# A change to a kernel

A Trainium2 kernel in raw Bass. Each change is traced through the code before it is run; then its result is given, and at the end why.

## The inputs

From the reference program:

~~~python
D_MODEL = 1024
BATCH = 1
SEQ = 256
DEPTH = 1
ATT_HEAD_DIM = 128
ATT_HEADS = 8
ATT_WIDTH = ATT_HEADS * ATT_HEAD_DIM
MOBA_BLOCK = 256
MOBA_TOPK = 3
MOBA_QCHUNK = 64
REL_BUCKETS = 32
REL_MAX_DIST = 2048
MLSTM_HEADS = 4
MLSTM_WIDTH = D_MODEL
MLSTM_HEAD_DIM = MLSTM_WIDTH // MLSTM_HEADS
MLSTM_CHUNK = 64
QKV_BLOCK = 4
CONV_WIDTH = 4
MIX_WIDTH = ATT_WIDTH + MLSTM_WIDTH
IN_COLS = 4 * ATT_WIDTH + 2 * MLSTM_WIDTH
RMS_EPS = 1e-6
LN_EPS = 1e-5
_first_inputs = first_inputs
_narrow_inputs = first_inputs
CHUNK = 64
Q_BLOCK = 128
HEAD_DIM = 64
N_DIFF_HEADS = 4
N_SB_HEADS = 8
DIFF_WIDTH = N_DIFF_HEADS * 2 * HEAD_DIM
SB_WIDTH = N_SB_HEADS * HEAD_DIM
MIX_WIDTH_2 = DIFF_WIDTH + SB_WIDTH
IN_WIDTH = 3 * MIX_WIDTH_2
D_FF = 4 * D_MODEL
ROPE_THETA = 10000.0
NORM_EPS = 1e-6
N_MOD = 6
DEPTH_3 = 2
MEM_LEN = 256
MEM_HEADS = 4
MEM_WIDTH = MEM_HEADS * HEAD_DIM
MIX_WIDTH_3 = D_MODEL
CONV_CH = MIX_WIDTH_3 - MEM_WIDTH
CONV_WIDTH_3 = 31
SWA_Q_HEADS = 12
WINDOW = 128
def setup_inputs(seed=0):
    out = dict(first_inputs(seed))
    for name, value in second_inputs(seed + 1).items():
        if name != "x":
            out[name + "_2"] = value
    for name, value in third_inputs(seed + 2).items():
        if name != "x":
            out[name + "_3"] = value
    return out
def setup_inputs(seed=0):
    import zlib
    import numpy as np
    out = dict(_drawn_inputs(seed))
    spreads = {}
    factors = {'mix_norm_g_2': 6.391,
     'lambda_q1_2': 3.499,
     'lambda_k1_2': 3.386,
     'lambda_k2_2': 3.326,
     'diff_subln_g_2': 3.196,
     'ffn_norm_g_2': 3.861,
     'mem_norm_g_3': 2.861,
     'mem_k_norm_g_3': 4.863,
     'cv_memq_norm_g_3': 5.591,
     'sw_k_norm_g_3': 2.979,
     'sw_memq_norm_g_3': 6.935}
    for name, (base, spread) in spreads.items():
        noise = np.random.default_rng([zlib.crc32(name.encode()), seed]).standard_normal(out[name].shape)
        drawn = base * np.exp(spread * noise) if base else spread * noise
        out[name] = jnp.asarray(drawn.astype(out[name].dtype))
    for name, factor in factors.items():
        out[name] = (out[name] * factor).astype(out[name].dtype)
    return out
~~~

## The kernel

This version passes the check below. Parts that the changes do not touch are left out, as marked.

~~~python
from contextlib import ExitStack
import numpy as np
import concourse.bass as bass
from concourse import mybir
F32 = mybir.dt.float32
F32R = mybir.dt.float32r
I32 = mybir.dt.int32
ALU = mybir.AluOpType
ACT = mybir.ActivationFunctionType
AX = mybir.AxisListType.X
P = 128
S = 256
NT = S // P
D = 1024
KC = D // P
# ... lines 16 to 20 left out
CONV, CONVW = 768, 31
# ... lines 22 to 42 left out
FFN = {"ff": ffn_order(("ff1",), "ff2", FF2 // 256), "dn": ffn_order(("gate", "up"), "down", FFD // 256)}
# ... lines 44 to 46 left out
SPLIT_SLOTS = 3
# ... lines 48 to 99 left out
    at, out, n = {}, [], 0
    for k, a in parts.items():
        at[k] = (n, n + a.shape[1])
# ... lines 103 to 107 left out
        self.name, self.sem, self.val, self.base = name, sem, val, base
# ... lines 109 to 128 left out
    def sig(self, name, *key, by=1):
        self.n[name] = self.n.get(name, 0) + by
        self.seen[(name,) + key] = self.n[name]
        return Signal(name, self.sem(name), self.value(name, self.n[name]), self.n[name])
    def at(self, name, *key):
        v = self.known.seen[(name,) + key] if self.known else 1
        return self.sem(name), self.value(name, v)
# ... lines 136 to 143 left out
    def bank(self, *key):
        return self.number(*key) % 4
    def fill(self, pe, *key):
        n = self.n
        self.seen[key] = n
        self.n += 1
        if n >= 4:
            name = f"drained{n % 4}"
            pe.wait_ge(self.c.sem(name), self.c.value(name, n // 4))
        return n % 4
# ... lines 154 to 158 left out
    def full(self, *key):
        n = self.number(*key)
        name = f"filled{n % 4}"
        return self.c.sem(name), self.c.value(name, n // 4 + 1)
    def free(self, *key):
        n = self.number(*key)
        name = f"drained{n % 4}"
        self.c.n[name] = max(self.c.n.get(name, 0), n // 4 + 1)
        return Signal(name, self.c.sem(name), self.c.value(name, n // 4 + 1), n // 4 + 1)
    def emptied(self, *key):
        n = self.number(*key)
        name = f"drained{n % 4}"
        return self.c.sem(name), self.c.value(name, n // 4 + 1)
# ... lines 172 to 175 left out
    def free(self, key, signal):
        n = self.number[key]
        self.freed[n] = (signal.name, signal.base)
# ... lines 179 to 204 left out
def program(nc, A, out, const_at, known=None, upto=9):
    c = Count(known[0] if known else None)
    J = Jobs(c, known[1] if known else None)
    W = Stream(c, known[2] if known else None)
    ctx = ExitStack()
    with ctx:
        c.make = lambda name: ctx.enter_context(nc.semaphore(name))
# ... lines 212 to 217 left out
        def C(name, n=0):
            a, b = const_at[name]
            v = consts[:, a:b]
            return v.rearrange("p (a b) -> p a b", a=n) if n else v
        ident, ones = C("ident"), C("ones")
        ring = sb("ring", RING, PIECE)
        xres = sb("xres", NT, D)
        nrm = sb("nrm", NT, D)
        wide = sb("wide", D)
        vcol = sb("vcol", 4, P)
        st = sb("st", 64)
# ... lines 229 to 231 left out
        aT = sb("aT", 512)
# ... lines 233 to 245 left out
        modc = sb("modc", 32)
# ... lines 247 to 252 left out
        with ExitStack() as phase:
            def sa(name, *shape):
                return phase.enter_context(nc.sbuf_tensor(name, [P, *shape], F32))
# ... lines 256 to 261 left out
        with ExitStack() as phase:
            def sp_(name, *shape, dt=F32R):
                return phase.enter_context(nc.sbuf_tensor(name, [P, *shape], dt))
# ... lines 265 to 271 left out
        with ExitStack() as phase:
            def se(name, *shape, dt=F32):
                return phase.enter_context(nc.sbuf_tensor(name, [P, *shape], dt))
            w_hi, w_lo = se("w_hi", SPLITS, PIECE // 2, dt=F32R), se("w_lo", SPLITS, PIECE // 2, dt=F32R)
            with ExitStack() as inner:
                def sf(name, *shape, dt=F32R):
                    return inner.enter_context(nc.sbuf_tensor(name, [P, *shape], dt))
# ... lines 279 to 284 left out
            eact = se("eact", 2, 512)
# ... lines 286 to 291 stand in the diff
            v = arena[:, unit * 1024 + off:unit * 1024 + off + n]
# ... lines 293 to 304 left out
        mix2 = U(12, 8, S)
        dlogit = U(9, 6, 512)
        gm, gf = U(15, D), U(14, D)
# ... lines 308 to 355 left out
        def vec(name, i=0):
            g, r = vat[name]
            if name == "cv_dw_w_3" and i >= 96:
                g, r, i = 3, 0, i - 96
            return vcol[:, g, r + i:r + i + 1]
# ... lines 361 to 474 left out
        def _(pe):
# ... lines 476 to 489 left out
            def done(last, *key):
                s = J.filled(*key)
                last.then_inc(s.sem, 1)
                return s
            def free(keys, signal):
                for k in keys:
                    W.free(k, signal)
            def turn(stage, src, n=KC):
                for q in range(n // 2):
                    b = J.fill(pe, stage, q)
                    for j in range(2):
                        for t in range(NT):
# ... lines 502 to 521 stand in the diff
                for t in range(NT):
# ... lines 523 to 556 left out
            def sum_rows(stage, name, n, mixT, ready=lambda k: None, ks=None, first=0, last_=None):
                last_ = n - 1 if last_ is None else last_
                for k in ks or range(n):
# ... lines 560 to 571 stand in the diff
# ... lines 572 to 601 left out
            def head_rms(stage, *qs):
                for q in qs:
                    pe.wait_ge(*c.at("squares", stage, q))
                    b = J.fill(pe, stage, q)
                    done(mm(ps[b][:, :], C("half"), hsq[:, q % 2, :], start=True, stop=True), stage, q)
# ... lines 607 to 609 left out
                done(nc.tensor.transpose(ps[b][:, 0:r], vrows[g][0:r, :], ident[0:r, 0:r]), "vec", g)
# ... lines 611 to 739 left out
            pe.wait_ge(*c.at("normed", "mlstm"))
            turn("mlstm", nrm)
# ... lines 742 to 749 stand in the diff
# ... lines 750 to 817 left out
            def ffn(stage):
                def split(hp):
                    pe.wait_ge(*c.at("ff_lo", stage, hp))
                    return w_hi[:, hp % SPLITS, :], w_lo[:, hp % SPLITS, :]
                def used(hp, last, job=None):
                    s = done(last, *job) if job else c.sig("ff_used", stage, hp)
                    if not job:
                        last.then_inc(s.sem, 1)
                    W.halves[stage, hp] = (s.name, s.base)
                n = FFN[stage][-1][1] + 1
                for p, (name, g) in enumerate(FFN[stage]):
                    rows = len(W.ffn_key(stage, p)) == 2
                    if rows:
                        pe.wait_ge(*c.at("f_ready", stage, g))
# ... lines 832 to 850 stand in the diff
                            hi, lo = split(hp)
                            hi, lo = (w.rearrange("p (k n) -> p k n", k=4) for w in (hi, lo))
                            for k in range(4):
                                kk = 4 * half + k
                                if p == 0 and kk % 2 == 0:
                                    pe.wait_ge(*c.at("h_split", {"ff": "ffn2", "dn": "cvf"}[stage], kk // 2))
# ... lines 857 to 862 left out
                    if (stage, name, g) == ("ff", "ff1", 12) and upto >= 3:
                        turn_memory()
# ... lines 865 to 872 stand in the diff
            turned("mem")
# ... lines 874 to 876 left out
            for t in range(NT):
                for k in range(KC):
# ... lines 879 to 893 stand in the diff
# ... lines 894 to 902 left out
            def cm_out(i):
                b = J.fill(pe, "cmO", i)
                for h in (2 * i, 2 * i + 1):
                    pe.wait_ge(*J.emptied("cmT", h))
                    m = 64 * (h % 2)
                    for t in range(NT):
                        for k in range(NT):
# ... lines 910 to 916 stand in the diff
            pe.wait_ge(*c.at("head_normed", "memk2", 0))
# ... lines 918 to 957 left out
            s = c.sig("piece_used", "cv", 3)
# ... lines 959 to 978 stand in the diff
                b = J.fill(pe, "swr", g)
                for x in range(2 * banks):
# ... lines 981 to 985 left out
            def rms_spread(g, banks):
                pe.wait_ge(*c.at("rms_rows", g))
                for y in range(banks):
                    b = J.fill(pe, "swb", g, y)
# ... lines 990 to 996 stand in the diff
            sw_project(1, 1)
# ... lines 998 to 1061 left out
                    pair_out(i - 3)
# ... lines 1063 to 1075 stand in the diff
            b = J.fill(pe, "slots")
# ... lines 1077 to 1101 left out
                def split(hp):
                    pe.wait_ge(*c.at(W.low_name(hp), hp))
                    return w_hi[:, hp % SPLITS, :], w_lo[:, hp % SPLITS, :]
# ... lines 1105 to 1156 left out
        def _(act):
            def do(ins, s=None):
                s = s or c.sig("act_step")
                ins.then_inc(s.sem, 1)
                act.wait_ge(s.sem, s.val)
# ... lines 1162 to 1183 left out
            def pair(buf, q):
                return buf[:, 2 * q:2 * q + 2, :].rearrange("p a b -> p (a b)")
# ... lines 1186 to 1199 left out
            def head_rms(stage, raws, q0=0):
                for q, raw in enumerate(raws, q0):
                    if q >= 2:
                        act.wait_ge(*J.full(stage, q - 2))
                    do(f(hsq[:, q % 2, :], raw, ACT.Square), c.sig("squares", stage, q))
                    act.wait_ge(*J.full(stage, q))
                    if q >= 2:
                        act.wait_ge(*c.at("head_normed", stage, q - 2))
                    do(f(rsw[:, q % 2, :], ps[J.bank(stage, q)][:, :], ACT.Sqrt, scale=1.0 / H64, bias=C("eps")[:, 0:1]),
                       J.free(stage, q))
# ... lines 1210 to 1229 left out
                    exps("b1", i, T384, i % 4)
# ... lines 1231 to 1252 left out
            for i in range(MH + 2):
                if i < MH:
                    act.wait_ge(*c.at("max_ready", "m", i))
                    for t, col, nk in T384:
                        x = logit[:, i % 4, col:col + nk * P]
                        do(f(x, x, ACT.Exp, bias=mcol[:, i, 2 + t:3 + t]))
# ... lines 1259 to 1269 stand in the diff
            def split_high(upto):
                for hp in range(split_at[0], upto):
                    key = SPLIT_KEYS[hp // 2]
                    if hp % 2 == 0:
                        act.wait_ge(*W.ready(key))
                    if hp >= SPLIT_SLOTS:
                        act.wait_ge(*W.split_used(hp - SPLIT_SLOTS))
# ... lines 1277 to 1282 stand in the diff
                if q == 1:
# ... lines 1284 to 1338 left out
            def ffn(stage, high, name_in, func):
                for p, (name, g) in enumerate(FFN[stage]):
                    high(2 * p + SPLITS + 1)
                    if name == name_in:
                        if g >= 2:
                            act.wait_ge(*c.at("f_ready", stage, g - 2))
# ... lines 1345 to 1355 stand in the diff
                for t in range(NT):
# ... lines 1357 to 1367 left out
            def taps(first, end):
                for n in range(first, end):
                    if n >= DIAGS:
                        act.wait_ge(*c.at("tap_used", n - DIAGS))
# ... lines 1372 to 1378 stand in the diff
            def gate(g):
                key = ("cvp", 3 + g)
                act.wait_ge(*J.full(*key))
# ... lines 1382 to 1401 left out
            act.wait_ge(*J.full("cvar"))
# ... lines 1403 to 1405 left out
            for k in range(CC):
                act.wait_ge(*c.at("conv_normed", k))
                do(f(mix3[:, k, :], cT[:, k, :], ACT.Silu, scale=vec("cv_ln_g_3", k), bias=vec("cv_ln_b_3", k)),
# ... lines 1409 to 1414 stand in the diff
            def sw_take(key, n, *parts):
                act.wait_ge(*J.full(*key))
                x = ps[J.bank(*key)]
                if n == 4:
                    act.wait_ge(*J.full("swr", 0))
                do(f(swsq[n % 4], x[:, :], ACT.Square), c.sig("sw_squares", n))
                for i, (dst, lo, cols, gain) in enumerate(parts):
                    do(f(dst, x[:, lo:lo + cols], ACT.Copy, scale=vec(gain)), J.free(*key) if i == len(parts) - 1 else None)
# ... lines 1423 to 1428 stand in the diff
                    sw_root(0)
# ... lines 1430 to 1434 left out
            for i in range(SW_PAIRS + SM_PAIRS + 2):
# ... lines 1436 to 1453 left out
                if i >= 2:
                    if i >= 4:
                        act.wait_ge(*J.full("aO", i - 4))
                    for h in (2 * i - 4, 2 * i - 3):
                        n = 384 if i - 2 < SW_PAIRS else 512
# ... lines 1459 to 1464 stand in the diff
            act.wait_ge(*c.at("rounds_ready"))
# ... lines 1466 to 1495 left out
        def _(dve):
            v = nc.vector
            def do(ins, s=None):
                s = s or c.sig("vec_step")
                ins.then_inc(s.sem, 1)
                dve.wait_ge(s.sem, s.val)
# ... lines 1502 to 1505 left out
            def bank(*key):
                dve.wait_ge(*J.full(*key))
                return ps[J.bank(*key)]
            def pair(buf, q):
                return buf[:, 2 * q:2 * q + 2, :].rearrange("p a b -> p (a b)")
            def flat(x):
                return x.rearrange("p a b -> p (a b)")
            def norm(stage, src, dst=nrm, before=lambda t: None):
                s0 = 4 * NORMS.index(stage)
                for t in range(NT):
                    before(t)
                    do(v.tensor_tensor_reduce(junk[:, :], src[:, t, :], src[:, t, :], 1.0, 0.0, ALU.mult, ALU.add,
                                              st[:, s0 + t:s0 + t + 1]), c.sig("squares_v", stage, t))
                for t in range(NT):
# ... lines 1520 to 1527 stand in the diff
                        do(v.tensor_scalar(dst[:, k0 + k, :], b[:, j * S:(j + 1) * S], gain(k), shift(k) if shift else None,
                                           ALU.mult, ALU.add if shift else ALU.bypass), J.free(stage, q) if j else None)
# ... lines 1530 to 1534 left out
                    do(v.tensor_scalar(x, b[:, 0:n], scale, None, ALU.mult), J.free(stage + "S", i))
                else:
                    do(v.scalar_tensor_tensor(x, b[:, 0:n], scale, bias, ALU.mult, ALU.add), J.free(stage + "S", i))
# ... lines 1538 to 1552 left out
            def head_normed(stage, raws, gain, q0=0):
                for q, raw in enumerate(raws, q0):
                    dve.wait_ge(*J.emptied(stage, q))
                    do(v.reciprocal(rsw[:, q % 2, :], rsw[:, q % 2, :]))
# ... lines 1557 to 1582 stand in the diff
                    for hp in range(at_[0], min(upto, 2 * len(FFN[stage]))):
# ... lines 1584 to 1586 left out
                        v.tensor_tensor(w_lo[:, hp % SPLITS, :], ring[:, W.place(key), lo:lo + PIECE // 2],
                                        w_hi[:, hp % SPLITS, :].bitcast(F32), ALU.subtract).then_inc(s.sem, 1)
# ... lines 1589 to 1631 left out
            do(v.tensor_copy(vcol[:, 0, 0:vload[0][0]], bank("vec", 0)[:, 0:vload[0][0]]), J.free("vec", 0))
# ... lines 1633 to 1733 left out
            for q in range(4):
                b = bank("mlstm", q)
                for j in range(2):
                    k = 2 * q + j
                    x = junk[:, j * S:(j + 1) * S]
                    do(v.tensor_scalar(x, xcT[:, k, :], vec("skip", k), None, ALU.mult))
# ... lines 1740 to 1752 stand in the diff
# ... lines 1753 to 1818 left out
            do(v.tensor_reduce(st[:, 44:52], junk[:, :].rearrange("p (a b) -> p a b", b=P), AX, ALU.add), c.sig("squares_v", "subln"))
# ... lines 1820 to 1822 left out
                do(v.tensor_tensor(x, x, spread(st[:, 52 + 4 * t:56 + 4 * t], P), ALU.mult), c.sig("normed", "subln") if t else None)
            for i in range(1, NSB // 2 + 2):
# ... lines 1825 to 1838 left out
                if i >= 2:
                    a = sbw[(i - 2) % 3][:, :, 384:768]
                    dve.wait_ge(*c.at("exp_done", "sb", i - 2))
# ... lines 1842 to 1848 stand in the diff
                if name == "ff1":
# ... lines 1850 to 1853 left out
                    if g == 8 and upto >= 3:
                        dve.wait_ge(c.sem("mem_in"), 16)
# ... lines 1856 to 1869 stand in the diff
                dve.wait_ge(*J.emptied("cvp", 3 + g))
# ... lines 1871 to 1932 left out
            for k in range(CC):
                v.tensor_tensor(cT[:, k, :], cT[:, k, :], lnw[:, 0, :], ALU.subtract).then_inc(c.sig("centred", k).sem, 1)
            dve.wait_ge(*J.emptied("cvar"))
            do(v.reciprocal(lnw[:, 1, :], lnw[:, 1, :]))
            for k in range(CC):
# ... lines 1938 to 1944 stand in the diff
                if name == "up":
                    x, b = ffa["dn"][:, g % 2, :], bank("up", g)
# ... lines 1947 to 1956 stand in the diff
                do(v.reciprocal(rms8[0:8, g, :], rms8[0:8, g, :]), c.sig("rms_rows", g))
# ... lines 1958 to 1967 left out
            for i in range(SW_PAIRS + SM_PAIRS + 3):
# ... lines 1969 to 1989 left out
                if 1 <= i <= SW_PAIRS + SM_PAIRS:
# ... lines 1991 to 1995 left out
                    for j in range(2):
                        for t, col, nk in T384 if p < SW_PAIRS else T512:
                            x = slog[:, (2 * p + j) % 6, col:col + nk * P]
# ... lines 1999 to 2008 stand in the diff
# ... lines 2009 to 2101 left out
            do(v.tensor_copy(mcol[:, 0, 0:1], ones[:, 0:1]), c.sig("x_ready", 5))
        @block.gpsimd
        def _(pool):
            g = nc.gpsimd
            def do(ins, s=None):
                s = s or c.sig("pool_step")
                ins.then_inc(s.sem, 1)
                pool.wait_ge(s.sem, s.val)
            def rstd(stage, src, dst, n, width, eps=RMS_EPS):
                do(g.tensor_scalar(dst, src, 1.0 / width, eps, ALU.mult, ALU.add))
                do(g.tensor_tensor(dst, dst, half_c[:, 0:n], ALU.pow), c.sig("rstd", *stage))
            def norm(stage):
                s0 = 4 * NORMS.index(stage)
                for t in range(NT):
                    pool.wait_ge(*c.at("squares_v", stage, t))
                    rstd((stage, t), st[:, s0 + t:s0 + t + 1], st[:, s0 + 2 + t:s0 + 3 + t], 1, D)
            pool.wait_ge(*c.at("exponent"))
            norm("pre")
            pool.wait_ge(*J.full("vm", 1, 1))
            for dst, col in ((gm, 2 * D), (gf, 5 * D)):
                pool.dma_start(dst, everywhere(A["ada_b_2"][:, col:col + D], D)).then_inc(c.sem("gates_bias_in"), 16)
            pool.wait_ge(*c.at("moments"))
# ... lines 2124 to 2156 stand in the diff
            n_rounds = pool.value_load(ridi[0:1, 15:16], min_val=NEXP, max_val=NROUND)
# ... lines 2158 to 2168 left out
X_READY = {"dn": 3, "so": 4}
NORMS = ["pre", "post1", "mix2", "ffn2", "mem", "final2", "cv", "cvf", "sw", "moe"]
# ... lines 2171 to 2178 left out
def build(core, inputs, upto=9):
    table, const_at = constants()
    known = None
    for _ in range(2):
# ... lines 2183 to 2186 left out
        for name, a in arrays.items():
            A[name] = nc.dram_tensor(f"in_{name}", a.shape, F32, kind="ExternalInput").ap()
# ... lines 2189 to 2197 left out
~~~

## The check

Each version is built for the chip and then run in the instruction-level simulator with its race detector on. The run must end, and the outputs must be finite and agree with the reference within bounds. A version can fail by a data race, a semaphore race, a deadlock, NaN or inf, wrong values, a read of memory that it has not written, or a refusal by the build. The simulator fills memory that was never written with NaN and refuses most reads of bytes that still belong to an earlier tile.

## Change 1, to the kernel above

~~~diff
--- before.py
+++ after.py
@@ -286,6 +286,8 @@
             hg_hi, hg_lo = se("hg_hi", KC, P, dt=F32R), se("hg_lo", KC, P, dt=F32R)
         ps = [ctx.enter_context(nc.psum_tensor(f"bank{i}", [P, 512], F32)) for i in range(4)]
         acc = [ctx.enter_context(nc.psum_tensor(f"sum{i}", [P, 512], F32)) for i in range(4)]
+        turner = [aT[:, t * P:(t + 1) * P] for t in range(NT)]
+        hparts = [junk[:, 0:512], nrm[:, 0, 0:512], junk[:, 512:1024], nrm[:, 0, 512:1024]]
         relrow = nc.dram_tensor("relrow", (P, HEADS1, 511), F32, kind="Internal").ap()
         def U(unit, *dims, off=0):
             n = int(np.prod(dims))
@@ -502,20 +504,31 @@
                             last = nc.tensor.transpose(ps[b][:, j * S + t * P:j * S + (t + 1) * P],
                                                        src[:, t, (2 * q + j) * P:(2 * q + j + 1) * P], ident)
                     done(last, stage, q)
+            def turn_x(stage):
+                banks = [J.fill(pe, stage, q) for q in range(KC // 2)]
+                for t in range(NT):
+                    pe.wait_ge(*c.at("normed", stage, t))
+                    for k in range(KC):
+                        last = mm(ps[banks[k // 2]][:, k % 2 * S + t * P:k % 2 * S + (t + 1) * P], xres[:, t, k * P:(k + 1) * P], turner[t],
+                                  start=True, stop=True)
+                        if t == NT - 1 and k % 2:
+                            done(last, stage, k // 2)
             def turned(stage, n=4):
                 for q in range(n):
                     pe.wait_ge(*J.emptied(stage, q))
-            def proj_T(stage, w, c0, q, hT=hT):
+            def proj_T(stage, w, c0, q, hT=hT, fresh=None):
                 b = J.fill(pe, stage, q)
                 for j in range(2):
                     for k in range(KC):
+                        if fresh and j == 0 and k % 2 == 0:
+                            pe.wait_ge(*J.emptied(fresh, k // 2))
                         last = mm(ps[b][:, j * S:(j + 1) * S], w[k][:, c0 + j * P:c0 + (j + 1) * P], hT[:, k, :],
                                   start=(k == 0), stop=(k == KC - 1))
                 return done(last, stage, q)
-            def cols_T(stage, name, col, cols=512):
+            def cols_T(stage, name, col, cols=512, fresh=None):
                 w, keys = chunks(name, col, cols)
                 for q in range(cols // 256):
-                    s = proj_T(stage, w, q * 256, col // 256 + q)
+                    s = proj_T(stage, w, q * 256, col // 256 + q, fresh=None if q else fresh)
                 free(keys, s)
             def cols_tok(stage, name, col):
                 w, keys = chunks(name, col)
@@ -560,12 +573,12 @@
                     w = landed((name, k)).rearrange("p (k n) -> p k n", k=2)
                     ready(k)
                     for t in range(NT):
-                        for j in range(2):
-                            for h in range(2):
+                        for h in range(2):
+                            for j in range(2):
                                 last = mm(acc[2 * t + h][:, :], mixT[:, 2 * k + j, t * P:(t + 1) * P],
                                           w[:, j, h * 512:(h + 1) * 512], start=(k == first and j == 0), stop=(k == last_ and j == 1))
-                        if k == last_ and t == 0:
-                            last.then_inc(c.sig("sums0", stage).sem, 1)
+                            if k == last_ and t + h < 2:
+                                last.then_inc(c.sig("sums", stage, 2 * t + h).sem, 1)
                     s = c.sig("piece_used", stage, k)
                     last.then_inc(s.sem, 1)
                     free([(name, k)], s)
@@ -742,8 +755,7 @@
             b1_out(4, 5, 6, 7)
             if upto < 2:
                 return
-            pe.wait_ge(*c.at("normed", "mix2"))
-            turn("mix2", nrm)
+            turn_x("mix2")
             for x, col in enumerate((0, 512)):
                 split_cols("dqk", "w_in2", col, ((2 * x,), (2 * x + 1,)), False)
             for q in range(4):
@@ -832,19 +844,30 @@
                     else:
                         b = J.fill(pe, name, g)
                     if rows:
-                        for y in range(2 * NT):
-                            half, t = (y % 2, y // 2) if g == n - 1 else (y // 2, y % 2)
+                        if g == n - 1:
+                            for x in range(2 * NT):
+                                t, h = x // 2, x % 2
+                                for half in range(2):
+                                    hi, lo = split(2 * p + half)
+                                    tok = slice(half * S + t * P, half * S + (t + 1) * P)
+                                    for y, (a, w) in enumerate(((f_hi, hi), (f_hi, lo), (f_lo, hi))):
+                                        last = mm(acc[x][:, :], a[:, g % 4, tok], w[:, h * 512:(h + 1) * 512],
+                                                  start=False, stop=(half == 1 and y == 2))
+                                    if x == 3:
+                                        used(2 * p + half, last)
+                                if x < 3:
+                                    last.then_inc(c.sig("sums", stage, x).sem, 1)
+                            continue
+                        for half in range(2):
                             hp = 2 * p + half
                             hi, lo = split(hp)
-                            tok = slice(half * S + t * P, half * S + (t + 1) * P)
-                            for x, (a, w) in enumerate(((f_hi, hi), (f_hi, lo), (f_lo, hi))):
-                                for h in range(2):
-                                    last = mm(acc[2 * t + h][:, :], a[:, g % 4, tok], w[:, h * 512:(h + 1) * 512],
-                                              start=(g + half + x == 0), stop=(g == n - 1 and half == 1 and x == 2))
-                            if t == 1:
-                                used(hp, last)
-                            elif half == 1 and g == n - 1:
-                                last.then_inc(c.sig("sums0", stage).sem, 1)
+                            for t in range(NT):
+                                tok = slice(half * S + t * P, half * S + (t + 1) * P)
+                                for x, (a, w) in enumerate(((f_hi, hi), (f_hi, lo), (f_lo, hi))):
+                                    for h in range(2):
+                                        last = mm(acc[2 * t + h][:, :], a[:, g % 4, tok], w[:, h * 512:(h + 1) * 512],
+                                                  start=(g + half + x == 0), stop=False)
+                            used(hp, last)
                     else:
                         for half in range(2):
                             hp = 2 * p + half
@@ -865,8 +888,7 @@
             def turn_memory():
                 pe.wait_ge(*c.at("normed", "mem"))
                 turn("mem", nrm)
-            pe.wait_ge(*c.at("normed", "ffn2"))
-            turn("ffn2", nrm)
+            turn_x("ffn2")
             ffn("ff")
             if upto < 3:
                 return
@@ -879,15 +901,13 @@
                     last = mm(ps[b][:, t * 256:(t + 1) * 256], memT[:, k, t * P:(t + 1) * P], w[k][:, 256:512],
                               start=(k == 0), stop=(k == KC - 1))
             free(keys, done(last, "memv"))
-            head_rms("memk2", 0)
             def mem_attend(stage, qsrc):
                 attend(stage, MEMH, T512,
                        lambda h, t, dst, nk: mm(dst, qsrc[64 * (h % 2):64 * (h % 2) + 64, h // 2, t * P:(t + 1) * P],
                                                 memkT[64 * (h % 2):64 * (h % 2) + 64, h // 2, :], start=True, stop=True),
                        lambda h: lambda k: memv[:, k, h * 64:(h + 1) * 64], lambda h: (64 * (h % 2), 64))
-            pe.wait_ge(*c.at("normed", "cv"))
-            turn("cv", nrm)
-            turned("cv")
+            turn_x("cv")
+            head_rms("memk2", 0)
             def cm_scores(h):
                 b, m = J.fill(pe, "cmS", h), 64 * (h % 2)
                 for t in range(NT):
@@ -910,7 +930,7 @@
                             last = mm(ps[b][m:m + 64, t * P:(t + 1) * P], memv[:, k, h * 64:(h + 1) * 64],
                                       probT[:, h % 2, (2 * t + k) * P:(2 * t + k + 1) * P], start=(k == 0), stop=(k == 1))
                 done(last, "cmO", i)
-            cols_T("cvp", "cv_in", 2 * CONV, 256)
+            cols_T("cvp", "cv_in", 2 * CONV, 256, fresh="cv")
             cols_T("cvp", "cv_in", CONV, 256)
             head_rms("cvq2", 1)
             cols_T("cvp", "cv_in", 0, 256)
@@ -959,20 +979,17 @@
             last.then_inc(s.sem, 1)
             free([("cv_out", 3)], s)
             sum_rows("cv", "cv_out", 4, mix3, lambda k: pe.wait_ge(*c.at("conv_act", 2 * k + 1)), (0, 1, 2), 3, 2)
-            pe.wait_ge(*c.at("normed", "cvf"))
-            turn("cvf", nrm)
+            turn_x("cvf")
             ffn("dn")
             if upto < 4:
                 return
-            pe.wait_ge(*c.at("normed", "sw"))
-            turn("sw", nrm)
-            turned("sw")
-            def sw_project(g, q):
+            turn_x("sw")
+            def sw_project(g, q, fresh=None):
                 w = []
                 for h in range(2):
                     v = landed(("sw_in", g, h)).rearrange("p (k n) -> p k n", k=4)
                     w += [v[:, k, :] for k in range(4)]
-                s = proj_T("swp", w, q * 256, 2 * g + q)
+                s = proj_T("swp", w, q * 256, 2 * g + q, fresh=fresh)
                 if q:
                     free([("sw_in", g, h) for h in range(2)], s)
             def rms_rows(g, banks):
@@ -990,7 +1007,7 @@
                     for j in range(2):
                         last = mm(ps[b][:, j * S:(j + 1) * S], C("rows8", 4)[0:8, 2 * y + j, :], rms8[0:8, g, :], start=True, stop=True)
                     done(last, "swb", g, y)
-            sw_project(0, 0)
+            sw_project(0, 0, fresh="sw")
             sw_project(0, 1)
             sw_project(1, 0)
             rms_rows(0, 2)
@@ -1063,13 +1080,13 @@
             sw_out(3)
             if upto < 5:
                 return
-            pe.wait_ge(*c.at("normed", "moe"))
-            turn("moe", nrm)
-            turned("moe")
+            turn_x("moe")
             pe.wait_ge(c.sem("rw_in"), 16)
             b = J.fill(pe, "router")
             for t in range(NT):
                 for k in range(KC):
+                    if t == 0 and k % 2 == 0:
+                        pe.wait_ge(*J.emptied("moe", k // 2))
                     last = mm(ps[b][:, t * 8:t * 8 + 8], hT[:, k, t * P:(t + 1) * P], rw[:, k, :], start=(k == 0), stop=(k == KC - 1))
             done(last, "router")
             pe.wait_ge(*c.at("selected"))
@@ -1259,11 +1276,40 @@
                     do(f(mcol[:, i, 6:8], mcol[:, i, 4:6], ACT.Exp, scale=-1.0), c.sig("exp_done", "m", i))
                 if 1 <= i <= MH:
                     probs_T("m", i - 1, T384, "mO")
-            for t in range(NT):
-                act.wait_ge(*(c.at("piece_used", "b1", 7) if t else c.at("sums0", "b1")))
-                for h in range(2):
-                    do(f(logit[:, 2 * t + h, :], acc[2 * t + h][:, :], ACT.Square, accum_out=st[:, 4 + 2 * t + h:5 + 2 * t + h]),
-                       c.sig("squares", "post1", t) if h else None)
+            def root(stage, t):
+                s0 = 4 * NORMS.index(stage)
+                act.wait_ge(*c.at("squares_v", stage, t))
+                do(f(st[:, s0 + 2 + t:s0 + 3 + t], st[:, s0 + t:s0 + t + 1], ACT.Sqrt, scale=1.0 / D, bias=C("eps")[:, 0:1]), c.sig("root", stage, t))
+            def gains(stage, gain):
+                for q in (1, 3):
+                    act.wait_ge(*J.full(stage, q))
+                    for j in range(2):
+                        k = 2 * q + j
+                        do(f(hT[:, k, :], ps[J.bank(stage, q)][:, j * S:(j + 1) * S], ACT.Copy, scale=gain(k)), J.free(stage, q) if j else None)
+            def high_gains(stage, gain, shift=None, hi=hT_hi):
+                def take(q):
+                    act.wait_ge(*J.full(stage, q))
+                    for j in range(2):
+                        k, x = 2 * q + j, hparts[q][:, j * S:(j + 1) * S]
+                        b = ps[J.bank(stage, q)][:, j * S:(j + 1) * S]
+                        do(f(x, b, ACT.Identity, scale=gain(k), bias=shift(k)) if shift else f(x, b, ACT.Copy, scale=gain(k)),
+                           J.free(stage, q) if j else None)
+                def high_part(q):
+                    act.wait_ge(*J.emptied(stage, q))
+                    do(f(pair(hi, q), hparts[q], ACT.Copy), c.sig("h_high", stage, q))
+                take(1)
+                high_part(0)
+                high_part(1)
+                high_part(2)
+                take(3)
+                high_part(3)
+            for x in range(2 * NT):
+                act.wait_ge(*(c.at("piece_used", "b1", 7) if x == 3 else c.at("sums", "b1", x)))
+                do(f(logit[:, x, :], acc[x][:, :], ACT.Square, accum_out=st[:, 4 + x:5 + x]), c.sig("squares", "post1", x // 2) if x % 2 else None)
+                if x % 2:
+                    t = x // 2
+                    act.wait_ge(*c.at("post1_sum", t))
+                    do(f(st[:, 40 + t:41 + t], st[:, 4 + 2 * t:5 + 2 * t], ACT.Sqrt, scale=1.0 / D, bias=C("eps")[:, 0:1]), c.sig("root", "post1", t))
             if upto < 2:
                 return
             split_at = [0]
@@ -1277,6 +1323,10 @@
                     lo = (hp % 2) * (PIECE // 2)
                     go(f(d_hi[:, hp % SPLIT_SLOTS, :], ring[:, W.place(key), lo:lo + PIECE // 2], ACT.Copy), c.sig("d_hi", hp))
                 split_at[0] = upto
+            split_high(SPLIT_SLOTS)
+            for t in range(NT):
+                root("mix2", t)
+            high_gains("mix2", lambda k: modc[:, 8 + k:9 + k], lambda k: modc[:, k:k + 1], dT_hi)
             split_high(7)
             for q in range(4):
                 copy(qraw[:, q, :], ("dqk", q))
@@ -1345,11 +1395,18 @@
                         copy(ffa[stage][:, g % 2, :], (name, g), func=func)
             high = high_parts("ff")
             high(SPLITS)
+            for t in range(NT):
+                root("ffn2", t)
+            high_gains("ffn2", lambda k: modc[:, 24 + k:25 + k], lambda k: modc[:, 16 + k:17 + k])
             ffn("ff", high, "ff1", ACT.Relu)
             if upto < 3:
                 return
+            for stage in ("final2", "cv"):
+                for t in range(NT):
+                    root(stage, t)
             copy(pair(memkT, 0), ("memk", 0))
             copy(memv[:, :, :].rearrange("p a b -> p (a b)"), ("memv",))
+            gains("cv", lambda k: vec("cv_attn_norm_g_3", k))
             head_rms("memk2", [pair(memkT, 0)])
             def cm_exps(h):
                 act.wait_ge(*c.at("cm_max", h))
@@ -1372,7 +1429,6 @@
                     k, d = CONV_TAPS[n]
                     col = vec("cv_dw_w_3", CC * (CONVW - 1 - d) + k)
                     go(f(diag[:, n % DIAGS, :], ident, ACT.Copy, scale=col), c.sig("tap_ready", n))
-            act.wait_ge(*c.at("normed", "cv"))
             taps(0, DIAGS)
             copy(pair(mqT, 0), ("cvp", 6))
             head_rms("cvq2", [pair(mqT, 0)], 1)
@@ -1409,6 +1465,9 @@
                    c.sig("conv_act", k))
             high = high_parts("dn")
             high(SPLITS)
+            for t in range(NT):
+                root("cvf", t)
+            high_gains("cvf", lambda k: vec("cv_ffn_norm_g_3", k))
             ffn("dn", high, "gate", ACT.Silu)
             if upto < 4:
                 return
@@ -1423,6 +1482,9 @@
             def sw_root(g):
                 act.wait_ge(*J.full("swr", g))
                 do(f(rms8[0:8, g, :], ps[J.bank("swr", g)][0:8, 0:S], ACT.Sqrt, scale=1.0 / H64, bias=C("eps")[0:8, 0:1]), J.free("swr", g))
+            for t in range(NT):
+                root("sw", t)
+            gains("sw", lambda k: vec("sw_attn_norm_g_3", k))
             for g in range(2):
                 sw_take(("swp", 2 * g), 2 * g, (flat(swq[:, 3 * g:3 * g + 2, :]), 0, 512, "sw_q_norm_g_3"))
                 if g:
@@ -1459,6 +1521,9 @@
                         copy(logit[:, h % 4, 0:n], ("aT", h), n)
             if upto < 5:
                 return
+            for t in range(NT):
+                root("moe", t)
+            gains("moe", lambda k: vec("sw_ffn_norm_g_3", k))
             act.wait_ge(*c.at("router_max"))
             for t in range(NT):
                 do(f(rt[:, 2, t, :], rt[:, 0, t, :], ACT.Exp, bias=xtr[:, t, 0:1]), c.sig("exp_done", "router") if t else None)
@@ -1520,8 +1585,8 @@
                     dve.wait_ge(*c.at("rstd", stage, t))
                     do(v.tensor_scalar(dst[:, t, :], src[:, t, :], st[:, s0 + 2 + t:s0 + 3 + t], None, ALU.mult),
                        c.sig("normed", stage) if t else None)
-            def gains(stage, gain, shift=None, n=KC, dst=hT, k0=0):
-                for q in range(n // 2):
+            def gains(stage, gain, shift=None, n=KC, dst=hT, k0=0, every=1):
+                for q in range(0, n // 2, every):
                     b = bank(stage, q)
                     for j in range(2):
                         k = 2 * q + j
@@ -1557,26 +1622,46 @@
                     do(v.scalar_tensor_tensor(raw, raw, gain[q - q0], rsw[:, q % 2, :], ALU.mult, ALU.mult),
                        c.sig("head_normed", stage, q))
             def add_sums(stage, last, gate=None):
-                def add(t):
-                    dve.wait_ge(*(c.at(*last) if t else c.at("sums0", stage)))
+                def add(t, h):
+                    dve.wait_ge(*(c.at(*last) if t + h == 2 else c.at("sums", stage, 2 * t + h)))
+                    x, a = xres[:, t, h * 512:(h + 1) * 512], acc[2 * t + h][:, :]
+                    if gate is not None:
+                        do(v.tensor_tensor(junk[:, 0:512], a, gate[:, h * 512:(h + 1) * 512], ALU.mult))
+                        a = junk[:, 0:512]
+                    do(v.tensor_tensor(x, x, a, ALU.add))
+                return add
+            def invert(stage, t):
+                s0 = 4 * NORMS.index(stage)
+                dve.wait_ge(*c.at("root", stage, t))
+                do(v.reciprocal(st[:, s0 + 2 + t:s0 + 3 + t], st[:, s0 + 2 + t:s0 + 3 + t]))
+                return st[:, s0 + 2 + t:s0 + 3 + t]
+            def squares_x(stage, make):
+                s0 = 4 * NORMS.index(stage)
+                for t in range(NT):
+                    part = st[:, s0 + 2 + t:s0 + 3 + t]
                     for h in range(2):
-                        x, a = xres[:, t, h * 512:(h + 1) * 512], acc[2 * t + h][:, :]
-                        if gate is not None:
-                            do(v.tensor_tensor(junk[:, 0:512], a, gate[:, h * 512:(h + 1) * 512], ALU.mult))
-                            a = junk[:, 0:512]
-                        do(v.tensor_tensor(x, x, a, ALU.add), c.sig("x_ready", X_READY[stage]) if stage in X_READY and t + h == 2 else None)
-                return add
+                        make(t, h)
+                        x = xres[:, t, h * 512:(h + 1) * 512]
+                        do(v.tensor_tensor_reduce(junk[:, 512:1024], x, x, 1.0, part if h else 0.0, ALU.mult, ALU.add,
+                                                  st[:, s0 + t:s0 + t + 1] if h else part), c.sig("squares_v", stage, t) if h else None)
+            def norm_x(stage, make):
+                squares_x(stage, make)
+                for t in range(NT):
+                    r = invert(stage, t)
+                    do(v.tensor_scalar(turner[t], ident, r, None, ALU.mult), c.sig("normed", stage, t))
+            def split_gains(stage, gain, shift=None, hi=hT_hi, lo=hT_lo):
+                for q in (0, 2):
+                    b = bank(stage, q)
+                    for j in range(2):
+                        k = 2 * q + j
+                        do(v.tensor_scalar(hparts[q][:, j * S:(j + 1) * S], b[:, j * S:(j + 1) * S], gain(k), shift(k) if shift else None,
+                                           ALU.mult, ALU.add if shift else ALU.bypass), J.free(stage, q) if j else None)
+                for q in range(KC // 2):
+                    dve.wait_ge(*c.at("h_high", stage, q))
+                    do(v.tensor_tensor(pair(lo, q), hparts[q], pair(hi, q).bitcast(F32), ALU.subtract), c.sig("h_split", stage, q))
             def split(hi, lo, x, s):
                 do(v.tensor_copy(hi, x))
                 do(v.tensor_tensor(lo, x, hi.bitcast(F32), ALU.subtract), s)
-            def split_gains(stage, gain, shift=None, hi=hT_hi, lo=hT_lo):
-                for q in range(KC // 2):
-                    b, x = bank(stage, q), junk[:, (q % 2) * 512:(q % 2) * 512 + 512]
-                    for j in range(2):
-                        k = 2 * q + j
-                        do(v.tensor_scalar(x[:, j * S:(j + 1) * S], b[:, j * S:(j + 1) * S], gain(k), shift(k) if shift else None,
-                                           ALU.mult, ALU.add if shift else ALU.bypass), J.free(stage, q) if j else None)
-                    split(pair(hi, q), pair(lo, q), x, c.sig("h_split", stage, q))
             def low_parts(stage):
                 at_ = [0]
                 def low(upto):
@@ -1740,13 +1825,17 @@
                     do(v.scalar_tensor_tensor(x, b[:, j * S:(j + 1) * S], vec("mh_norm", k), x, ALU.mult, ALU.add))
                     do(v.tensor_tensor(mix1[:, 8 + k, :], mix1[:, 8 + k, :], x, ALU.mult), J.free("mlstm", q) if j else None)
             dve.wait_ge(c.sem("wide_in"), 16)
-            def post1(t):
-                dve.wait_ge(*c.at("rstd", "post1", t))
-                for h in range(2):
-                    cs = slice(h * 512, (h + 1) * 512)
-                    do(v.scalar_tensor_tensor(nrm[:, t, cs], acc[2 * t + h][:, :], st[:, 40 + t:41 + t], wide[:, cs], ALU.mult, ALU.mult))
-                    do(v.tensor_tensor(xres[:, t, cs], xres[:, t, cs], nrm[:, t, cs], ALU.add), c.sig("x_ready", 1) if t + h == 2 else None)
-            norm("mix2", xres, before=post1)
+            for t in range(NT):
+                dve.wait_ge(*c.at("squares", "post1", t))
+                do(v.tensor_tensor(st[:, 4 + 2 * t:5 + 2 * t], st[:, 4 + 2 * t:5 + 2 * t], st[:, 5 + 2 * t:6 + 2 * t], ALU.add), c.sig("post1_sum", t))
+            def post1(t, h):
+                if h == 0:
+                    dve.wait_ge(*c.at("root", "post1", t))
+                    do(v.reciprocal(st[:, 40 + t:41 + t], st[:, 40 + t:41 + t]))
+                cs = slice(h * 512, (h + 1) * 512)
+                do(v.scalar_tensor_tensor(nrm[:, t, cs], acc[2 * t + h][:, :], st[:, 40 + t:41 + t], wide[:, cs], ALU.mult, ALU.mult))
+                do(v.tensor_tensor(xres[:, t, cs], xres[:, t, cs], nrm[:, t, cs], ALU.add), c.sig("x_ready", 1) if t + h == 2 else None)
+            norm_x("mix2", post1)
             if upto < 2:
                 return
             dve.wait_ge(c.sem("small_in"), 80)
@@ -1842,7 +1931,7 @@
                     do(v.tensor_tensor(a, a, earlier, ALU.mult), c.sig("sticks_ready", i - 2))
             low = low_parts("ff")
             low(SPLITS)
-            norm("ffn2", xres, before=add_sums("b2", ("piece_used", "b2", 3), gm))
+            norm_x("ffn2", add_sums("b2", ("piece_used", "b2", 3), gm))
             split_gains("ffn2", lambda k: modc[:, 24 + k:25 + k], lambda k: modc[:, 16 + k:17 + k])
             for p, (name, g) in enumerate(FFN["ff"]):
                 low(2 * p + SPLITS + 1)
@@ -1856,14 +1945,17 @@
                         norm("mem", memx)
                     if g == 12 and upto >= 3:
                         gains("mem", lambda k: vec("mem_norm_g_3", k), dst=memT)
-            norm("final2", xres, before=add_sums("ff", ("ff_used", "ff", 2 * len(FFN["ff"]) - 1), gf))
+            squares_x("final2", add_sums("ff", ("ff_used", "ff", 2 * len(FFN["ff"]) - 1), gf))
             dve.wait_ge(c.sem("final_gain_in"), 16)
-            def final2(t):
-                do(v.tensor_tensor(xres[:, t, :], nrm[:, t, :], wide[:, :], ALU.mult), c.sig("x_ready", 2) if t else None)
-            norm("cv", xres, before=final2)
+            def final2(t, h):
+                if h == 0:
+                    invert("final2", t)
+                x, r = xres[:, t, h * 512:(h + 1) * 512], st[:, 4 * NORMS.index("final2") + 2 + t:4 * NORMS.index("final2") + 3 + t]
+                do(v.scalar_tensor_tensor(x, x, r, wide[:, h * 512:(h + 1) * 512], ALU.mult, ALU.mult))
+            norm_x("cv", final2)
             if upto < 3:
                 return
-            gains("cv", lambda k: vec("cv_attn_norm_g_3", k))
+            gains("cv", lambda k: vec("cv_attn_norm_g_3", k), every=2)
             head_normed("memk2", [pair(memkT, 0)], [vec("mem_k_norm_g_3")])
             def glu(g):
                 b = bank("cvp", g)
@@ -1938,7 +2030,7 @@
                 v.tensor_tensor(cT[:, k, :], cT[:, k, :], lnw[:, 1, :], ALU.mult).then_inc(c.sig("conv_normed", k).sem, 1)
             low = low_parts("dn")
             low(SPLITS)
-            norm("cvf", xres, before=add_sums("cv", ("piece_used", "cv", 2)))
+            norm_x("cvf", add_sums("cv", ("piece_used", "cv", 2)))
             split_gains("cvf", lambda k: vec("cv_ffn_norm_g_3", k))
             for p, (name, g) in enumerate(FFN["dn"]):
                 low(2 * p + SPLITS + 1)
@@ -1947,10 +2039,10 @@
                     dve.wait_ge(*J.emptied("gate", g))
                     do(v.tensor_tensor(x, x, b[:, :], ALU.mult), J.free("up", g))
                     f_split("dn", g)
-            norm("sw", xres, before=add_sums("dn", ("ff_used", "dn", 2 * len(FFN["dn"]) - 1)))
+            norm_x("sw", add_sums("dn", ("ff_used", "dn", 2 * len(FFN["dn"]) - 1)))
             if upto < 4:
                 return
-            gains("sw", lambda k: vec("sw_attn_norm_g_3", k))
+            gains("sw", lambda k: vec("sw_attn_norm_g_3", k), every=2)
             do(v.tensor_scalar(fsink[:, :], sinkb[:, :], -1.0, None, ALU.mult))
             def rms_invert(g):
                 dve.wait_ge(*J.emptied("swr", g))
@@ -1999,10 +2091,12 @@
                             do(v.tensor_scalar(x, x, m[:, 12 + 2 * j + t:13 + 2 * j + t], None, ALU.mult), c.sig("pair_probs", p) if t + j == 2 else None)
                 if i >= 3:
                     do(v.tensor_copy(mix3[:, i - 3, :], bank("aO", i - 3)[:, 0:S]), J.free("aO", i - 3))
-            norm("moe", xres, before=add_sums("so", ("piece_used", "so", 3)))
+            norm_x("moe", add_sums("so", ("piece_used", "so", 3)))
             if upto < 5:
                 return
-            gains("moe", lambda k: vec("sw_ffn_norm_g_3", k))
+            gains("moe", lambda k: vec("sw_ffn_norm_g_3", k), every=2)
+            for t in range(NT):
+                do(v.tensor_scalar(nrm[:, t, :], xres[:, t, :], st[:, 4 * NORMS.index("moe") + 2 + t:4 * NORMS.index("moe") + 3 + t], None, ALU.mult))
             do(v.tensor_copy(flat(rt[:, 0, :, :]), bank("router")[:, 0:16]), J.free("router"))
             for t in range(NT):
                 l = rt[:, 0, t, :]
@@ -2124,33 +2218,24 @@
             var = cmp[:, 1, 1:1 + 4 * MH:2]
             do(g.tensor_scalar(var, var, LN_EPS, None, ALU.add))
             do(g.tensor_tensor(var, var, half_c[:, 0:2 * MH], ALU.pow), c.sig("rstd", "mlstm"))
-            for t in range(NT):
-                pool.wait_ge(*c.at("squares", "post1", t))
-                do(g.tensor_tensor(st[:, 4 + 2 * t:5 + 2 * t], st[:, 4 + 2 * t:5 + 2 * t], st[:, 5 + 2 * t:6 + 2 * t], ALU.add))
-                rstd(("post1", t), st[:, 4 + 2 * t:5 + 2 * t], st[:, 40 + t:41 + t], 1, D)
-            norm("mix2")
             if upto < 2:
                 return
             pool.wait_ge(*c.at("x_ready", 1))
             pool.dma_start(wide[:, :], everywhere(A["final_norm_g_2"], D)).then_inc(c.sem("final_gain_in"), 16)
             pool.wait_ge(*c.at("squares_v", "subln"))
             rstd(("subln",), st[:, 44:52], st[:, 52:60], 8, P)
-            norm("ffn2")
             if upto >= 3:
+                pool.wait_ge(*c.at("normed", "ffn2", 1))
                 pool.dma_start(memx, A["mem_3"].rearrange("a (t p) d -> p (a t) d", p=P)).then_inc(c.sem("mem_in"), 16)
                 norm("mem")
-            norm("final2")
-            norm("cv")
             if upto < 3:
                 return
-            norm("cvf")
-            norm("sw")
             if upto < 4:
                 return
+            pool.wait_ge(*c.at("normed", "sw", 1))
             for h in range(SWAH):
                 do(g.tensor_scalar(swbias[h], C("reach"), -(2.0 ** (-8.0 * (h + 1) / SWAH)) * H64 ** 0.5, 0.0, ALU.mult, ALU.add),
                    c.sig("sw_bias") if h == SWAH - 1 else None)
-            norm("moe")
             if upto < 5:
                 return
             pool.wait_ge(*c.at("rounds_ready"))
~~~

### Trace

1. Hunks in order.
 - Names: `turner` (aT columns 0:256) and `hparts` (junk halves and nrm[:,0] halves).
 - PE: `turn_x` (four `ps` banks, xres, turner); `fresh` waits; `sum_rows` swaps j/h and signals "sums"; the last ffn row piece is reordered; turns are replaced for mix2, ffn2, cv, cvf, sw, moe; `head_rms("memk2")` moves after cv's turn.
 - ACT: `root`, `gains`, `high_gains`, post1 root.
 - DVE: `add_sums(t, h)`, `squares_x`, `norm_x`, half of the gains, a new `split_gains`, post1, final2, and nrm for moe.
 - Pool: rstd blocks removed, two "normed" waits added.

2. Value of `turn_x`. lhsT is xres[:, t, 128 columns] and the moving operand is ident scaled per partition by r. The matmul is lhsT.T @ rhs, so out[d, tok] = x[tok, d]·r[tok], the old normalised transpose. For k=0, t=0 it writes bank0 columns 0:128; k=1, t=0 columns 256:384; k=7, t=1 bank3 columns 384:512. Each is a single start/stop matmul on its own columns. The Trainium skill says a starting matmul clears bits over the bank but not data, and nothing accumulates here, so earlier columns survive.

3. Does a reader enter a bank while PE still writes it? `done` fires at t=1, odd k, for bank k//2, after all four writes. PE matmuls complete in program order per the Trainium skill. DVE takes q=0,2 and ACT takes q=1,3, in different banks. Closed.

4. Can reserving four banks before `normed` deadlock? For cv the numbers run memk n, memv n+1, cv n+2 to n+5. cv2 and cv3 need memk and memv drained. ACT runs root final2 ×2, root cv ×2, then those copies. DVE emits `squares_v` final2 for both t, then inverts final2 and emits cv squares; neither waits for PE past the ff sums. So ACT reaches the copies and PE continues. memk2 is n+6 and needs cv0 drained by DVE's `gains`, which precedes `head_normed`. On ACT, `gains("cv")` precedes `head_rms("memk2")`, matching PE's new order. No cycle.

5. `fresh`: proj_T waits for `emptied(fresh, 0..3)` before k=0,2,4,6 of j=0. Every hT chunk k is covered by k//2 and freed only after its second j write; `do` waits on each write. cols_T passes it only at q=0, and later projections follow on PE. The router does the same at t=0.

6. `sum_rows` signals: at k=last_, (t,h)=(0,0),(0,1),(1,0) satisfy t+h<2 and give x=0,1,2; (1,1) takes piece_used. Each `last` belongs to the finished acc[x] after j=1. `add` waits sums for 2t+h in {0,1,2} and `last` for t+h==2. These match, and the four acc banks are separate, so DVE may read acc[0] while PE writes acc[1].

7. ffn rows. For g<n-1, start is true only when g+half+x==0, once per acc bank as t,h vary. At g=n-1 each bank adds halves 0 and 1, three products each, with start=False. x=0,1,2 signal sums; x=3 issues used(2p) and then used(2p+1), the latter being the final ff_used. `continue` skips the tail for a row piece; the visible tail test concerns "ff1" only, while lines 857 to 862 are left out.

8. Norm scratch. `squares_x` h=0 writes st[s0+2+t]; h=1 takes that [P,1] as its initial value and writes st[s0+t], then signals. ACT overwrites st[s0+2+t] only after squares_v, and DVE inverts after root. moe uses st 36 to 39, and post1 uses 40 and 41 beside subln at 44. A pointer scalar is a legal DVE operand form; whether the builder takes one in this argument is not printed. Epsilon enters as the ACT bias C("eps"), with scale 1/D.

9. post1: ACT does squares x=0,1, waits post1_sum 0, takes the root, then x=2,3. DVE waits squares t=0, adds, then waits t=1. Beside PE's sums, ACT's t=1 squares need only its own root 0. DVE reads acc only after both squares, so no bank is shared at once. x_ready 1 is still raised at t+h=2, and Pool overwrites wide after it.

10. hparts. DVE writes junk 0:512 and 512:1024; ACT writes nrm[:,0] halves. ACT's high_part waits `emptied` for each q before reading; DVE subtracts only after h_high q, and DVE's next junk write follows h_high 3. So ACT's junk reads are closed. Could ACT overwrite nrm that post1 still reads? take(1) waits J.full, which follows normed, which follows post1 on DVE. For ffn2 and cvf, PE's old turn reads precede in PE order. `norm("mem")` reuses nrm after split_gains.

11. ACT order at mix2: split_high(3) needs no split_used, since hp<SPLIT_SLOTS; roots follow, then high_gains, then split_high(7), which needs PE progress after h_split. Putting split_high(7) after the gains avoids a wait on PE that waits on ACT.

12. xres and turner reuse. final2 and the add_sums rewrite xres only after sums from later PE work, so turn_x has read it. Each turner rewrite follows the same chain. Other uses of aT are left out; the mix2 write follows b1's sums.

13. Removed signals include x_ready 2, 3 and 4, and the "normed" without t of the changed stages. The printed waiters are x_ready 1 and the re-keyed normed entries; other waiters would be in left-out lines. Pool's memx load now waits normed ffn2, and swbias waits normed sw, each later than the old squares_v wait. ACT's dropped normed cv wait is implied by J.full("cv").

14. moe: nrm is rebuilt by DVE from xres and the inverted st before "selected", which gates PE's later use. No hparts use remains by then.

15. Forecast: no printed line gives a race, cycle or wrong value. The riskiest new access is ACT reading and writing hparts shared with DVE, closed by `J.emptied(stage, q)` and the h_high waits. The residue is unseen aT users, unseen x_ready waiters and the pointer initial value. A pass is expected.

Verdict before the run: it passes the check (chance of passing: 80 in 100).

### Result

The version passed the check. It also gave the right result on a Trainium2 chip.

## Why change 1 passed

A near version failed with a data race:

~~~text
PsumBankConflict: PSUM bank conflict (core 0): Activation READ(bank3) and the earlier DVE READ(bank3) both use PSUM bank 3, partitions 0-31, and nothing orders them: the earlier instruction is DVE instruction #364 and engine Activation is only synchronized with DVE instructions through #356.
[cut]
~~~

From that version to this one (the hunks that bear on the fault; one other is left out):

~~~diff
--- before.py
+++ after.py
@@ -288,4 +288,5 @@
         acc = [ctx.enter_context(nc.psum_tensor(f"sum{i}", [P, 512], F32)) for i in range(4)]
         turner = [aT[:, t * P:(t + 1) * P] for t in range(NT)]
+        hparts = [junk[:, 0:512], nrm[:, 0, 0:512], junk[:, 512:1024], nrm[:, 0, 512:1024]]
         relrow = nc.dram_tensor("relrow", (P, HEADS1, 511), F32, kind="Internal").ap()
         def U(unit, *dims, off=0):
@@ -1287,13 +1288,20 @@
                         do(f(hT[:, k, :], ps[J.bank(stage, q)][:, j * S:(j + 1) * S], ACT.Copy, scale=gain(k)), J.free(stage, q) if j else None)
             def high_gains(stage, gain, shift=None, hi=hT_hi):
-                for q in range(KC // 2):
+                def take(q):
                     act.wait_ge(*J.full(stage, q))
                     for j in range(2):
-                        k = 2 * q + j
-                        s = c.sig("h_high", stage, q) if j else None
-                        if shift:
-                            do(f(hi[:, k, :], ps[J.bank(stage, q)][:, j * S:(j + 1) * S], ACT.Identity, scale=gain(k), bias=shift(k)), s)
-                        else:
-                            do(f(hi[:, k, :], ps[J.bank(stage, q)][:, j * S:(j + 1) * S], ACT.Copy, scale=gain(k)), s)
+                        k, x = 2 * q + j, hparts[q][:, j * S:(j + 1) * S]
+                        b = ps[J.bank(stage, q)][:, j * S:(j + 1) * S]
+                        do(f(x, b, ACT.Identity, scale=gain(k), bias=shift(k)) if shift else f(x, b, ACT.Copy, scale=gain(k)),
+                           J.free(stage, q) if j else None)
+                def high_part(q):
+                    act.wait_ge(*J.emptied(stage, q))
+                    do(f(pair(hi, q), hparts[q], ACT.Copy), c.sig("h_high", stage, q))
+                take(1)
+                high_part(0)
+                high_part(1)
+                high_part(2)
+                take(3)
+                high_part(3)
             for x in range(2 * NT):
                 act.wait_ge(*(c.at("piece_used", "b1", 7) if x == 3 else c.at("sums", "b1", x)))
@@ -1643,19 +1651,13 @@
                     do(v.tensor_scalar(turner[t], ident, r, None, ALU.mult), c.sig("normed", stage, t))
             def split_gains(stage, gain, shift=None, hi=hT_hi, lo=hT_lo):
+                for q in (0, 2):
+                    b = bank(stage, q)
+                    for j in range(2):
+                        k = 2 * q + j
+                        do(v.tensor_scalar(hparts[q][:, j * S:(j + 1) * S], b[:, j * S:(j + 1) * S], gain(k), shift(k) if shift else None,
+                                           ALU.mult, ALU.add if shift else ALU.bypass), J.free(stage, q) if j else None)
                 for q in range(KC // 2):
-                    b, x = bank(stage, q), junk[:, (q % 2) * 512:(q % 2) * 512 + 512]
-                    if shift:
-                        for j in range(2):
-                            k = 2 * q + j
-                            do(v.tensor_scalar(x[:, j * S:(j + 1) * S], b[:, j * S:(j + 1) * S], gain(k), shift(k), ALU.mult, ALU.add),
-                               J.free(stage, q) if j else None)
-                        dve.wait_ge(*c.at("h_high", stage, q))
-                        do(v.tensor_tensor(pair(lo, q), x, pair(hi, q).bitcast(F32), ALU.subtract), c.sig("h_split", stage, q))
-                    else:
-                        dve.wait_ge(*c.at("h_high", stage, q))
-                        for j in range(2):
-                            k = 2 * q + j
-                            do(v.scalar_tensor_tensor(lo[:, k, :], b[:, j * S:(j + 1) * S], gain(k), hi[:, k, :].bitcast(F32), ALU.mult, ALU.subtract),
-                               c.sig("h_split", stage, q) if j else None)
+                    dve.wait_ge(*c.at("h_high", stage, q))
+                    do(v.tensor_tensor(pair(lo, q), hparts[q], pair(hi, q).bitcast(F32), ALU.subtract), c.sig("h_split", stage, q))
             def split(hi, lo, x, s):
                 do(v.tensor_copy(hi, x))
~~~

The deciding rule, which the PSUM skill page and the message both state, is that two engines may not be in one PSUM bank at once over the same partitions, reads included. The place most easily broken is the high/low split of the transposed activations, which ACT and DVE now share.

In the near version ACT's `for q in range(KC // 2)` read every bank straight after `act.wait_ge(*J.full(stage, q))`. In the `if shift` branch DVE also read every bank, after `bank(stage, q)`, before its wait for `h_high`. Both engines waited only for the fill, so nothing ordered the two reads. The message reports exactly that: an Activation READ and a DVE READ of bank3. The pair is likely the `shift` call for "mix2" or "ffn2", since the other branch waits for `h_high` first.

Here DVE reads banks only in `for q in (0, 2)`, and ACT only in `take(1)` and `take(3)`. The four consecutive job numbers give four different banks. The engines exchange the values through SBUF `hparts`: ACT's `act.wait_ge(*J.emptied(stage, q))` precedes its read, and DVE's `dve.wait_ge(*c.at("h_high", stage, q))` precedes the subtraction.

The trace in hindsight. The forecast was right. Step 3 decided it, with "DVE takes q=0,2 and ACT takes q=1,3, in different banks", and step 10 closed the `hparts` exchange.

Step 13 is false in "The printed waiters are x_ready 1 and the re-keyed normed entries": `c.at("normed", "mem")` and `c.at("normed", "mlstm")` are also printed and keep the two-part key.

Step 12 on other users of `aT`, step 13 on unseen `x_ready` waiters, and step 4's job numbering rested in part on left-out lines. The pass settles these doubts for this run, along with step 8's pointer initial value, which the build accepted.

To carry over. When work on freshly filled PSUM banks is split between ACT and DVE, check that no bank is read by both after the same fill wait alone, since two reads also conflict. Then check that each SBUF exchange between them has a wait in each direction needed.
